# A change to a kernel

A Trainium2 kernel in raw Bass. Each change is traced through the code before it is run; then its result is given, and at the end why.

## The inputs

From the reference program:

~~~python
D_MODEL = 2048
BATCH = 1
SEQ = 1024
DEPTH = 1
CTX_LEN = 256
GRID_W = 64
MIX_WIDTH = D_MODEL
POOL_WIDTH = MIX_WIDTH // 2
SSM_WIDTH = MIX_WIDTH - POOL_WIDTH
POOL_WINDOWS = (2, 4, 8, 16)
POOL_GROUPS = len(POOL_WINDOWS)
POOL_GROUP_W = POOL_WIDTH // POOL_GROUPS
SSM_GROUP_CH = 16
SSM_GROUPS = SSM_WIDTH // SSM_GROUP_CH
SSM_STATE = 64
DT_MIN = 1e-3
DT_MAX = 1e-1
EPS = 1e-6
kernel_name = "hybrid_pool_s5_prefix_dit_block"
_drawn_inputs = setup_inputs
def setup_inputs(seed: int = 0) -> dict:
    key = jax.random.key(seed)
    k = jax.random.split(key, 24)
    nrm = jax.random.normal
    D, G, N, H = D_MODEL, SSM_GROUPS, SSM_STATE, SSM_GROUP_CH
    n_idx = jnp.arange(N, dtype=jnp.float32)
    return {
        "x": nrm(k[0], (BATCH, SEQ, D), jnp.float32),
        "c": nrm(k[1], (BATCH, D), jnp.float32),
        "ctx": nrm(k[2], (BATCH, CTX_LEN, D), jnp.float32),
        "c_ctx": nrm(k[3], (D,), jnp.float32),
        "ada_w": nrm(k[4], (DEPTH, D, 3 * D), jnp.float32) * (0.5 * D ** -0.5),
        "ada_b": 0.01 * nrm(k[5], (DEPTH, 3 * D), jnp.float32),
        "norm_g": 1.0 + 0.01 * nrm(k[6], (DEPTH, D), jnp.float32),
        "in_w": nrm(k[7], (DEPTH, D, 2 * MIX_WIDTH), jnp.float32) * D ** -0.5,
        "pool_w": nrm(k[8], (DEPTH, POOL_GROUPS, POOL_GROUP_W, POOL_GROUP_W), jnp.float32) * POOL_GROUP_W ** -0.5,
        "pool_scale": 1.0 + 0.1 * nrm(k[9], (DEPTH, POOL_WIDTH), jnp.float32),
        "s5_lam_re": -0.5 + 0.01 * nrm(k[10], (DEPTH, 2, G, N), jnp.float32),
        "s5_lam_im": jnp.pi * n_idx + 0.01 * nrm(k[11], (DEPTH, 2, G, N), jnp.float32),
        "s5_log_dt": jax.random.uniform(k[12], (DEPTH, 2, G), jnp.float32,
                                        minval=math.log(DT_MIN), maxval=math.log(DT_MAX)),
        "s5_b_re": nrm(k[13], (DEPTH, 2, G, N, H), jnp.float32) * (2 * H) ** -0.5,
        "s5_b_im": nrm(k[14], (DEPTH, 2, G, N, H), jnp.float32) * (2 * H) ** -0.5,
        "s5_c_re": nrm(k[15], (DEPTH, 2, G, H, N), jnp.float32) * N ** -0.5,
        "s5_c_im": nrm(k[16], (DEPTH, 2, G, H, N), jnp.float32) * N ** -0.5,
        "s5_d": nrm(k[17], (DEPTH, SSM_WIDTH), jnp.float32),
        "glu_w": nrm(k[18], (DEPTH, SSM_WIDTH, 2 * SSM_WIDTH), jnp.float32) * SSM_WIDTH ** -0.5,
        "glu_b": 0.01 * nrm(k[19], (DEPTH, 2 * SSM_WIDTH), jnp.float32),
        "out_w": nrm(k[20], (DEPTH, MIX_WIDTH, D), jnp.float32) * MIX_WIDTH ** -0.5,
        "final_g": 1.0 + 0.01 * nrm(k[21], (D,), jnp.float32),
    }
def setup_inputs(seed=0):
    import zlib
    import numpy as np
    out = dict(_drawn_inputs(seed))
    spreads = {}
    factors = {'ctx': 64.0,
     'c_ctx': 64.0,
     'ada_b': 8.0,
     'norm_g': 31.402,
     'pool_scale': 4.068,
     's5_lam_re': 64.0,
     's5_lam_im': 54.392,
     's5_log_dt': 64.0,
     's5_b_re': 64.0,
     's5_b_im': 64.0,
     's5_c_re': 64.0,
     's5_c_im': 64.0,
     'glu_b': 64.0,
     'final_g': 29.898}
    for name, (base, spread) in spreads.items():
        noise = np.random.default_rng([zlib.crc32(name.encode()), seed]).standard_normal(out[name].shape)
        drawn = base * np.exp(spread * noise) if base else spread * noise
        out[name] = __import__('jax').numpy.asarray(drawn.astype(out[name].dtype))
    for name, factor in factors.items():
        out[name] = (out[name] * factor).astype(out[name].dtype)
    return out
~~~

## The kernel

This version passes the check below. Parts that the changes do not touch are left out, as marked.

~~~python
import math
from contextlib import ExitStack
import numpy as np
import concourse.bass as bass
from concourse import mybir
D = 2048
T = 1024
TC = 256
GW = 64
GR = T // GW
PW = D // 2
SW = D // 2
WINDOWS = (2, 4, 8, 16)
PGW = PW // len(WINDOWS)
SG, SH, SN = 64, 16, 64
KT = D // 128
L = 8
CX, CC = T // L, TC // L
SEQC = CX + CC
# ... lines 20 to 23 left out
NB = 512
LANES = 2 * L - 1
JP = L + 2
V_C, V_CC, V_ADAB, V_NG, V_GLUB, V_PS, V_END = 0, 16, 32, 80, 96, 112, 120
def hybrid_block(nc, x, c, ctx_in, c_ctx, ada_w, ada_b, norm_g, in_w, pool_w, pool_scale,
# ... lines 29 to 33 left out
    ds = bass.ds
    es = ExitStack()
    with es:
# ... lines 37 to 53 left out
        HI, LO, RAW = BASE, BASE + 65536, BASE + 131072
        WHI, WLO = RAW + 8192, RAW + 16384
        SMALL = RAW + 24576
        WK = SMALL + 2528
        def at(name, shape, offset, dt=f32):
            return nc.alloc_sbuf_tensor_at(name, shape, dt, offset=offset)
        act_hi = at("act_hi", [128, KT, T], HI, f32r)
        act_lo = at("act_lo", [128, KT, T], LO, f32r)
# ... lines 62 to 65 left out
        def small(name, shape, dt=f32):
# ... lines 67 to 70 left out
        ident = small("ident", [128, 128])
# ... lines 72 to 80 left out
        modT = at("modT", [128, 2, KT, 2], WK + 51712)
        gmul = at("gmul", [128, KT, 2], WK + 51968)
        ada_buf = [at(f"ada_buf{s}", [128, D], HI + 8192 * s) for s in range(4)]
        x_tile = [at(f"x_tile{s}", [128, D], HI + 32768 + 8192 * s) for s in range(2)]
        xT = at("xT", [128, KT, T], LO)
        cT = at("cT", [128, KT, TC], WK)
        c_lo = at("c_lo", [128, KT, TC], WK, f32r)
        c_hi = at("c_hi", [128, KT, TC], WK + 16384, f32r)
        ust = at("ust", [128, 2, L, XC], WK + 32768)
        vecs = at("vecs", [V_END, 128], WK + 32768)
        d_nat = at("d_nat", [SG, SH], WK + 32768 + 512)
        d_rep = at("d_rep", [SG, L, SH], WK + 32768 + 1024)
        ada_row = at("ada_row", [128, 2, NB], WK + 32768 + 512)
        sq_junk = at("sq_junk", [128, NB], WK + 32768 + 4608 + 5120 + 8192, bf16)
# ... lines 95 to 101 stand in the diff
        dt_col = at("dt_col", [128, 8], SA + 256 * (len(names) + 1))
        dt_bits = at("dt_bits", [128, 1], SA + 256 * (len(names) + 1) + 64, i32)
        pw_ = at("pw", [128, L + 1, 2, SN], SA + 256 * (len(names) + 2))
# ... lines 105 to 114 stand in the diff
        WORK_BYTES = 46464
        assert WK + WORK_BYTES + 8192 <= 229376
        z_st = [at(f"z_st{s}", [128, NB], WK + WORK_BYTES + 2048 * s) for s in range(4)]
        w_ = [WK]
        def work(name, shape):
            t = at(name, shape, w_[0])
            w_[0] += 4 * int(np.prod(shape[1:]))
# ... lines 122 to 126 left out
        H = work("H", [128, GQ, 2, CX])
# ... lines 128 to 130 left out
        BZ = work("BZ", [128, 2, GQ, 2, SH])
        E = work("E", [128, 2, 2, GQ * SN])
        TG = work("TG", [128, 2, 256])
        F = work("F", [128, GQ, 2, JP, SH])
        yst = at("yst", [128, GQ, CX], w_[0])
        strip = work("strip", [SH, GQ, LANES, SH])
        R = work("R", [128, GQ, 2, SEQC])
        TV = work("TV", [128, 2, GQ * JP * SH])
        G = work("G", [128, GQ, 2, SEQC])
# ... lines 140 to 159 left out
        S = {}
        def sm(name):
            if name not in S:
                S[name] = es.enter_context(nc.semaphore(name))
            return S[name]
# ... lines 165 to 169 left out
        ps = es.enter_context(nc.psum_tensor("ps", [128, 8, NB], f32))
        block = es.enter_context(nc.Block())
        PROJ = 12
# ... lines 173 to 182 left out
        def _(sp):
            for v, row, n in vec_src:
                flat = v.rearrange("o (r q) -> (o r) q", q=128) if len(v.shape) == 2 else v.rearrange("(r q) -> r q", q=128)
                sp.dma_start(vecs[row:row + n, :], flat).then_inc(sm("vecs_loaded"), 16)
            sp.dma_start(d_nat[:, :], d_skip.rearrange("o (g h) -> (o g) h", h=SH)).then_inc(sm("d_loaded"), 16)
            def apart(semaphore, value):
                sp.wait_ge(semaphore, value)
                sp.sem_inc(sm("sp_passed"), 1)
# ... lines 191 to 199 stand in the diff
            def raw_free(t):
                apart(sm("w_lo_ready"), t - 1)
            def in_tile(col, a, s):
                sp.dma_start(w_raw[s][:, :].rearrange("p (b n) -> p b n", b=4),
                             in_tiles[:, a, :, ds(col, 256)]).then_inc(sm(f"w_loaded{s}"), 16)
            for j in range(4):
                if j < 2:
                    sp.wait_ge(sm("params_stored"), 16 * 3)
                else:
                    raw_free(T_SSM + j)
                in_tile(PW, j, j % 2)
            with sp.Fori(1, 4) as i:
                for j in range(4):
                    raw_free(i * 4 + (T_SSM + j))
                    in_tile(i * 256 + PW, j, j % 2)
            def proj_tile(i, j):
                raw_free(i * PROJ + (T_Z + j))
                i_, part = i + j // PROJ, j % PROJ // 4
# ... lines 218 to 221 left out
            def load_u(q):
                for g in range(GQ):
                    sp.dma_start(X[:, g, :], u_q[ds(q, 1), :, :, g, :].rearrange("o t h c -> (o t) h c")).then_inc(sm("xq_loaded"), 16)
# ... lines 225 to 231 left out
            def load_c(q):
                sp.dma_start(CQ[:, :, :, :], ctab[:, ds(q * GQ, GQ), :, :]).then_inc(sm("cq_loaded"), 16)
                sp.dma_start(QQ[:, :, :, :], qtab[:, ds(q * GQ, GQ), :, :]).then_inc(sm("cq_loaded"), 16)
            def load_b(q):
                for d_ in range(2):
                    rows = slice(64 * d_, 64 * d_ + 64)
                    sp.dma_start(BZ[rows, d_, :, :, :], btab[rows, ds(q * GQ, GQ), :, :]).then_inc(sm("bz_loaded"), 16)
            y_q = y_scr.rearrange("(q g h) t c -> q t h g c", g=GQ, h=SH)
            def lay_taps(q):
                for t_ in range(L):
                    sp.dma_start(M[SH * t_:SH * (t_ + 1), :, :],
                                 strip[:, :, L - 1 - t_:2 * L - 1 - t_, :].rearrange("p g a b -> p g (a b)")).then_inc(sm("m_loaded"), 16)
# ... lines 244 to 334 left out
            with sp.Fori(0, 4) as i:
                for j, a in enumerate(OUT_ORDER):
                    raw_free(i * 8 + (T_OUT + j))
                    sp.dma_start(w_raw[j % 2][:, :].rearrange("p (b n) -> p b n", b=2),
                                 out_tiles[:, a, :, ds(i * NB, NB)]).then_inc(sm(f"w_loaded{j % 2}"), 16)
# ... lines 340 to 346 left out
        def _(pe):
            pe.sem_inc(sm("y_done"), START["y_done"])
            pe.sem_inc(sm("s_done"), START["s_done"])
            def x_transposes(i, s):
                pe.wait_ge(sm("xn_ready"), i + 1)
                for kb in range(4):
# ... lines 353 to 356 left out
                    for r in range(4):
                        k = 4 * kb + r
                        mm = pe.transpose(ps[:, 2 + b, 128 * r:128 * (r + 1)], x_tile[s][:, 128 * k:128 * (k + 1)], ident[:, :])
                    mm.then_inc(sm(f"tr_done{b}"), 1)
            def ada_matmuls(n, k, piece, s, first, last):
                pe.wait_ge(sm(f"ada_loaded{s}"), 16 * (n // 4 + 1))
                for q in range(4):
                    mm = pe.matmul(ps[32 * q:32 * q + 2, piece, :], cs[:, k, :], ada_buf[s][:, NB * q:NB * (q + 1)],
                                   start=first, stop=last)
                mm.then_inc(sm("ada_used"), 1)
            pe.wait_ge(sm("ident_ready"), 2)
            pe.wait_ge(sm("vecs_loaded"), 16 * len(vec_src))
            pe.transpose(ps[:, 7, 0:V_END], vecs[:, :], ident[0:V_END, 0:V_END]).then_inc(sm("vT_done"), 1)
# ... lines 370 to 404 stand in the diff
            pe.wait_ge(sm("pf_evicted"), 8)
            pe.wait_ge(sm("pbk_evicted"), 8)
            for q in range(4):
                for h in range(2):
                    for r in range(4):
                        mm = pe.matmul(ps[:, 2 + q, (4 * h + r) * 2:(4 * h + r) * 2 + 2],
                                       ada_row[32 * q:32 * q + 2, h, 128 * r:128 * (r + 1)],
                                       ident[32 * q:32 * q + 2, 32 * q:32 * q + 2], start=True, stop=True)
            mm.then_inc(sm("mod_done"), 1)
# ... lines 414 to 419 left out
            def in_tile(t, s, j, g, ctx):
                pe.wait_ge(sm("w_lo_ready"), t + 1)
                for kk in range(4):
                    k = 4 * j + kk
                    if ctx:
                        pe.wait_ge(sm("h_ready"), k + 1)
                        if kk == 0:
                            pe.wait_ge(sm("hc_ready"), j + 1)
                    for m in range(2):
# ... lines 429 to 432 left out
                        for n in range(2):
                            a = (act_hi[:, k, NB * n:NB * (n + 1)], act_lo[:, k, NB * n:NB * (n + 1)])
                            mm = three(2 * m + n, NB, w, a, k == 0, k == KT - 1)
                        if ctx:
                            mm = three(4 + m, TC, w, (c_hi[:, k, :], c_lo[:, k, :]), k == 0, k == KT - 1)
# ... lines 438 to 443 left out
            def ssm_states(q):
# ... lines 445 to 448 left out
                for g in range(GQ):
                    for ri in range(2):
                        for d_, rhs in ((0, X[:, g, 0:SEQC]), (1, X[:, g, XC - 1:CC - 1:-1])):
                            mm = pe.matmul(ps[64 * d_:64 * d_ + 64, 4 + g, ri * SEQC:(ri + 1) * SEQC],
                                           E[:, d_, ri, SN * g:SN * (g + 1)], rhs, start=True, stop=True)
                mm.then_inc(sm("s_done"), 1)
            def ssm_strips(q):
# ... lines 456 to 458 left out
                for g in range(GQ):
                    o_ = LANES * SH * (g % 2)
                    for d_, lo_, j0 in ((1, 0, 2), (0, (L - 1) * SH, 0)):
                        for ri in range(2):
                            mm = pe.matmul(ps[0:SH, 4 + g // 2, o_ + lo_:o_ + lo_ + L * SH], BZ[:, d_, g, ri, :],
# ... lines 464 to 529 left out
            with pe.Fori(0, 4) as i:
                for j, a_ in enumerate(OUT_ORDER):
                    pe.wait_ge(sm("w_lo_ready"), i * 8 + (T_OUT + j + 1))
                    s = j % 2
                    for kk in range(2):
# ... lines 535 to 539 left out
                        for tok in range(8):
# ... lines 541 to 548 left out
                            mm = pe.matmul(ps[:, tok, :], al, wh, start=False, stop=last)
# ... lines 550 to 553 left out
        def _(act):
            act.sem_inc(sm("bank_free0"), START["bank_free0"])
            act.sem_inc(sm("bank_free1"), START["bank_free1"])
            act.sem_inc(sm("strip_evicted"), START["strip_evicted"])
            act.sem_inc(sm("y_evicted"), START["y_evicted"])
            for n in range(4):
                act.sem_inc(sm(f"zst_stored{n}"), START[f"zst_stored{n}"])
            def split_hi(t, s, n_loaded):
                act.wait_ge(sm(f"w_loaded{s}"), n_loaded)
                if not isinstance(t, int) or t >= 2:
                    act.wait_ge(sm("w_used"), t - 1)
                act.activation(w_hi[s][:, :], w_raw[s][:, :], ACT.Copy).then_inc(sm("w_hi_ready"), 1)
# ... lines 566 to 572 left out
            def x_norm(i, s, n_sq, n_ld):
                act.wait_ge(sm(f"xt_loaded{s}"), n_ld)
# ... lines 575 to 579 left out
            def x_evict(i, dst, col):
                for kb in (0, 2):
                    act.wait_ge(sm("tr_done0"), 2 * i + kb // 2 + 1)
                    act.activation(dst[:, 4 * kb:4 * kb + 4, ds(col, 128)],
                                   ps[:, 2, :].rearrange("p (r n) -> p r n", r=4), ACT.Copy).then_inc(sm("tr_evicted0"), 1)
            for s in range(2):
                x_norm(s, s, 4 * s, 16)
# ... lines 587 to 601 stand in the diff
                src = ps[0:64, 4, 0:64 * nb[r]]
                if r < 3:
                    dst = q_st[0:64, :, :, 4 * r:4 * r + nb[r] // 2].rearrange("p g ri j -> p j ri g")
                    src = src.rearrange("p (j ri g) -> p j ri g", ri=2, g=SG)
                    for ri in range(2):
                        e_ = act.activation(dst[:, :, ri, :], src[:, :, ri, :], ACT.Copy)
                elif r < 7:
                    dst = b_st[0:64, :, :, 4 * (r - 3):4 * (r - 3) + 4].rearrange("p g ri h -> p h ri g")
                    src = src.rearrange("p (h ri g) -> p h ri g", ri=2, g=SG)
                    for ri in range(2):
                        e_ = act.activation(dst[:, :, ri, :], src[:, :, ri, :], ACT.Copy)
# ... lines 613 to 619 stand in the diff
            act.wait_ge(sm("pf_evicted"), 8)
            act.wait_ge(sm("pbk_evicted"), 8)
            act.wait_ge(sm("q_zeroed"), 1)
            act.wait_ge(sm("ct_evicted"), 8)
            act.dma_start(qtab, q_st[:, :, :, :]).then_inc(sm("params_stored"), 16)
            act.dma_start(btab, b_st[:, :, :, :]).then_inc(sm("params_stored"), 16)
            act.dma_start(ctab, c_st[:, :, :, :]).then_inc(sm("params_stored"), 16)
            act.wait_ge(sm("ada_used"), 32)
# ... lines 628 to 630 left out
            def h_split(ks):
                with act.Fori(*ks) as k:
                    act.wait_ge(sm("h_scaled"), k + 1)
                    act.activation(act_hi[:, ds(k, 1), :], xT[:, ds(k, 1), :], ACT.Copy).then_inc(sm("h_hi_ready"), 1)
            def u_evict(i):
                act.wait_ge(sm("u_stored"), i * 16)
                for m in range(2):
# ... lines 638 to 644 left out
                    for c0 in (0, SEQC):
                        e_ = act.activation(ust[:, m, :, c0:c0 + CC],
                                            ps[:, 4 + m, 0:TC].rearrange("p (c t) -> p t c", t=L), ACT.Copy)
                    e_.then_inc(sm(f"bank_free{m}"), 1)
                act.wait_ge(*past("bank_free1", i + 1))
                act.dma_start(u_scr.rearrange("(a m p) t c -> p a m (t c)", m=2, p=128)[:, ds(i, 1), :, :].rearrange("p o m f -> p (o m) f"),
                              ust[:, :, :, :].rearrange("p m t c -> p m (t c)")).then_inc(sm("u_stored"), 16)
            split_hi(0, 0, 16)
            split_hi(1, 1, 16)
# ... lines 654 to 665 stand in the diff
                tiles(T_SSM, 4, i, (1, 2, 3, 4))
                u_evict(i)
            def evict_store(i, sub):
                func = ACT.Silu if sub < 2 else ACT.Copy
                for m in range(2):
# ... lines 671 to 674 left out
                    for n in range(2):
# ... lines 676 to 679 left out
                        if sub < 2:
                            dst = z_scr.rearrange("(a s m p) t -> p a s m t", s=2, m=2, p=128)[:, ds(i, 1), sub, m, NB * n:NB * (n + 1)]
                        else:
                            dst = up_scr.rearrange("(a m p) t -> p a m t", m=2, p=128)[:, ds(i, 1), m, NB * n:NB * (n + 1)]
                        act.dma_start(dst, z_st[row][:, :].unsqueeze(1)).then_inc(sm(f"zst_stored{row}"), 16)
                    act.sem_inc(sm(f"bank_free{m}"), 1)
            def taps(q):
                act.wait_ge(sm("strip_done"), q + 1)
                act.wait_ge(*past("yst_stored", q * 64))
                act.activation(strip[:, :, :, :].rearrange("p (b g) a c -> p b (g a c)", b=2),
                               ps[0:SH, 4:6, 0:2 * LANES * SH], ACT.Copy).then_inc(sm("strip_evicted"), 1)
# ... lines 691 to 763 left out
            for tok in range(0, 8, 2):
                act.activation(yfin[tok // 4][:, tok % 4, :], yfin[tok // 4][:, tok % 4, :], ACT.Copy,
                               scale=rsq[:, 2, tok:tok + 1]).then_inc(sm("out_a_ready"), 1)
        @block.vector
        def _(dve):
# ... lines 769 to 775 left out
            def link(ins):
                chained[0] += 1
                ins.then_inc(sm("dve_chain"), 1)
                dve.wait_ge(sm("dve_chain"), chained[1] + chained[0])
# ... lines 780 to 793 left out
            TT, TS, STT = dve.tensor_tensor, dve.tensor_scalar, dve.scalar_tensor_tensor
# ... lines 795 to 801 left out
            dve.tensor_copy(d_rep[:, :, :], d_nat[:, :].unsqueeze(1).broadcast_to([SG, L, SH])).then_inc(sm("d_rep_ready"), 1)
# ... lines 803 to 807 left out
            dve.tensor_copy(dT[:, :], ps[:, 6, 0:SG]).then_inc(sm("dT_ready"), 1)
            def x_scale(i, s):
# ... lines 810 to 813 left out
                TS(x_tile[s][:, :], x_tile[s][:, :], rs[:, 2:3], None, ALU.mult).then_inc(sm("xn_ready"), 1)
            def x_evict(i, dst, col):
                for kb in (1, 3):
                    dve.wait_ge(sm("tr_done1"), 2 * i + kb // 2 + 1)
                    dve.tensor_copy(dst[:, 4 * kb:4 * kb + 4, ds(col, 128)],
                                    ps[:, 3, :].rearrange("p (r n) -> p r n", r=4)).then_inc(sm("tr_evicted1"), 1)
# ... lines 820 to 905 stand in the diff
            nb = [8, 8, 2] + [8] * 4 + [3]
            for r in range(8):
                dve.wait_ge(sm("pt_done"), r + 1)
                src = ps[64:128, 5, 0:64 * nb[r]]
                if r < 3:
                    src = src.rearrange("p (j ri g) -> p j ri g", ri=2, g=SG)
                    n_, top = nb[r] // 2, L + 1 - 4 * r
                    dst = q_st[64:128, :, :, top:(top - n_ if top - n_ >= 0 else None):-1].rearrange("p g ri j -> p j ri g")
                    for ri in range(2):
                        e_ = dve.tensor_copy(dst[:, :, ri, :], src[:, :, ri, :])
                elif r < 7:
                    dst = b_st[64:128, :, :, 4 * (r - 3):4 * (r - 3) + 4].rearrange("p g ri h -> p h ri g")
                    src = src.rearrange("p (h ri g) -> p h ri g", ri=2, g=SG)
                    for ri in range(2):
                        e_ = dve.tensor_copy(dst[:, :, ri, :], src[:, :, ri, :])
# ... lines 921 to 930 stand in the diff
                        vT[:, V_ADAB:V_ADAB + 32].rearrange("p (h k) -> p h k", h=2)[:, :, 4 * q:4 * q + 4].unsqueeze(3)
                        .broadcast_to([128, 2, 4, 2]), ALU.add)
            link(e_)
            dve.sem_inc(sm("mod_evicted"), 1)
            link(STT(gmul[:, :, :], modT[:, 1, :, :], 1.0, vT[:, V_NG:V_NG + 16].unsqueeze(2).broadcast_to([128, KT, 2]),
                     ALU.add, ALU.mult))
            def split_lo(t, s):
                dve.wait_ge(sm("w_hi_ready"), t + 1)
                TT(w_lo[s][:, :], w_raw[s][:, :], w_hi[s][:, :].bitcast(f32), ALU.subtract).then_inc(sm("w_lo_ready"), 1)
# ... lines 940 to 966 stand in the diff
                tiles(T_SSM, 4, i, (1, 2, 3, 4))
            dve.wait_ge(sm("w_used"), T_Z)
            dve.wait_ge(sm("u_stored"), 16 * 4)
            link(dve.memset(BZ[0:64, 1, :, :, :], 0.0))
            link(dve.memset(BZ[64:128, 0, :, :, :], 0.0))
            dve.sem_inc(sm("bz_zeroed"), 1)
            def c_powers(q):
# ... lines 974 to 984 left out
                dve.sem_inc(sm("f_ready"), 1)
            def recurrence(q):
                dve.wait_ge(sm("r_ready"), q + 1)
                dve.wait_ge(*past("s_done", q + 1))
                for r in range(2):
                    src = ps[:, 4 + 2 * r:6 + 2 * r, 0:2 * SEQC].rearrange("p g (ri c) -> p g ri c", ri=2)
# ... lines 991 to 996 left out
                dve.sem_inc(sm("s_read"), 1)
# ... lines 998 to 1002 left out
            def states(q):
                for r in range(2):
                    gs = slice(2 * r, 2 * r + 2)
                    src = G[:, gs, :, CC - 1:SEQC - 1]
# ... lines 1007 to 1132 left out
            dve.sem_inc(sm("rs_ready"), 1)
            for tok in range(8):
                if tok % 2 == 1:
                    TS(yfin[tok // 4][:, tok % 4, :], yfin[tok // 4][:, tok % 4, :], rsq[:, 2, tok:tok + 1], None, ALU.mult) \
                        .then_inc(sm("out_v_ready"), 1)
                STT(yb[:, tok, :], yb[:, tok, :], rsq[:, 2, tok:tok + 1], fg_bc[:, 3 * NB:], ALU.mult, ALU.mult) \
# ... lines 1139 to 1145 stand in the diff
                ins.then_inc(sm("gp_chain"), 1)
                gp.wait_ge(sm("gp_chain"), chained[1] + chained[0])
            class repeat:
                def __init__(self, lo, hi, per):
                    self.lo, self.hi, self.per, self.f = lo, hi, per, gp.Fori(lo, hi)
# ... lines 1151 to 1159 left out
            gp.memset(ident[:, :], 0.0).then_inc(sm("ident_ready"), 1)
            gp.wait_ge(sm("ident_ready"), 1)
            gp.affine_select(out=ident[:, :], in_=ident[:, :], compare_op=ALU.not_equal, fill=1.0, base=0,
                             pattern=[[-1, 128]], channel_multiplier=1).then_inc(sm("ident_ready"), 1)
# ... lines 1164 to 1182 stand in the diff
                    src = pw_[rows, 0:L, :, :] if d_ == 1 else pw_[rows, L - 1::-1, :, :]
                    for ri in range(2):
                        gp.dma_start(p_scr[:, d_, :, ri, g, :], src[:, :, ri, :]).then_inc(sm("p_stored"), 16)
# ... lines 1186 to 1195 stand in the diff
            link(gp.memset(R[:, :, 0, 0], 1.0))
            link(gp.memset(R[:, :, 1, 0], 0.0))
            spans = [(0, 1, 1), (0, 2, 2), (0, 4, 4), (0, 8, 8), (0, 16, 16), (0, 32, 32), (0, 64, 32), (32, 64, 32),
                     (0, 128, SEQC - 1 - 128)]
            with repeat(0, NQ, 16 + 1 + 4 * len(spans)) as q:
                for d_ in range(2):
                    gp.wait_ge(sm("ptab_loaded"), q * 64 + 32 * (d_ + 1))
# ... lines 1203 to 1211 left out
                    gp.sem_inc(sm("e_ready"), 1)
                gp.wait_ge(*past("hs_ready", q))
                link(gp.tensor_copy(R[:, :, :, 1], wT[:, 0:2, ds(q * GQ, GQ)].rearrange("p w g -> p g w")))
                for s0, m, n in spans:
                    src = R[:, :, :, s0 + 1:s0 + n + 1]
# ... lines 1217 to 1219 left out
                    o_ = slice(m + s0 + 1, m + s0 + 1 + n)
                    link(TT(R[:, :, 0, o_], t0[:, :, 0, :], t1[:, :, 1, :], ALU.subtract))
                    link(TT(R[:, :, 1, o_], t0[:, :, 1, :], t1[:, :, 0, :], ALU.add))
                gp.sem_inc(sm("r_ready"), 1)
# ... lines 1224 to 1233 left out
            for g, w in enumerate(WINDOWS):
# ... lines 1235 to 1240 left out
                for m in range(2):
# ... lines 1242 to 1245 left out
                    d_, n = 1, rows
# ... lines 1247 to 1338 left out
    for i, (shape, dtype) in enumerate(_OUTS):
# ... lines 1340 to 1344 left out
~~~

## The check

Each version is built for the chip and then run in the instruction-level simulator with its race detector on. The run must end, and the outputs must be finite and agree with the reference within bounds. A version can fail by a data race, a semaphore race, a deadlock, NaN or inf, wrong values, a read of memory that it has not written, or a refusal by the build. The simulator fills memory that was never written with NaN and refuses most reads of bytes that still belong to an earlier tile. The race detector takes semaphore waits and drains, with what follows from them, as order. Queue order serves between TensorE's matmuls and transposes, except in the row-tile case below; on another engine it does not order a compute instruction's write after an earlier compute instruction's read, whatever the distance. It also counts as data races, when nothing orders them, two engines on one PSUM bank and 32-partition quadrant, reads included; two matmuls from different row tiles of one tiling mode into one bank and quadrant; and two Pool instructions in which different Q7 cores both read or both write the same 16 partitions, the cores being counted from each operand's start partition. A wait on an engine's compute instruction covers its earlier compute instructions. Most reads of SBUF or PSUM bytes last written under another tensor's name are refused, padding included.

## Change 1, to the kernel above

~~~diff
--- before.py
+++ after.py
@@ -95,7 +95,7 @@
         SA, SB = HI + 49152, RAW
         pp = {}
         names = ["lre", "lim", "zr", "zi", "n", "t", "r", "p", "e", "y", "sh", "s1", "cm", "inv", "t2", "t3",
-                 "kr", "ki", "y8", "wr", "wi", "r8"]
+                 "kr", "ki", "y8", "wr", "wi", "r8", "step"]
         for i, n_ in enumerate(names):
             pp[n_] = at(f"p_{n_}", [128, SN], SA + 256 * i)
         e_bits = at("e_bits", [128, SN], SA + 256 * len(names), i32)
@@ -105,10 +105,10 @@
         ptmp = at("ptmp", [128, 2, 4, 2, SN], SA + 256 * (len(names) + 2) + 4608)
         assert 256 * (len(names) + 2) + 4608 + 4096 <= 16384
         b_nat = at("b_nat", [128, 2, SN, SH], SB)
-        b_bar = at("b_bar", [128, SH, 2, SN], SB + 8192)
-        b_tmp = at("b_tmp", [128, 2, SH, SN], SB + 16384)
-        c_nat = at("c_nat", [128, 8, 3, 2, SN], SB)
-        c_st = at("c_st", [128, SG, 3, SH], SB + 12288)
+        b_bar = at("b_bar", [128, SH, 2, SN], SB + 16384)
+        b_tmp = at("b_tmp", [128, 2, SH, SN], SB + 8192)
+        c_nat = at("c_nat", [128, 8, 3, 2, SN], WK + 16384)
+        c_st = at("c_st", [128, SG, 3, SH], SB)
         q_st = at("q_st", [128, SG, 2, JP], WK + 32768 + 4608)
         b_st = at("b_st", [128, SG, 2, SH], WK + 32768 + 4608 + 5120)
         assert WK + 32768 + 4608 + 5120 + 8192 <= 229368
@@ -191,9 +191,19 @@
             def ada_load(k, piece, s, buf=ada_buf):
                 sp.dma_start(buf[s][:, :].unsqueeze(1), ada_rows[:, ds(k, 1), piece * D:(piece + 1) * D]) \
                     .then_inc(sm(f"ada_loaded{s}"), 16)
-            for s in range(4):
-                ada_load(s // 2, s % 2, s)
-            with sp.Fori(1, 8) as i:
+            for s in range(2):
+                sp.dma_start(x_tile[s][:, :], ctx_in[0, 128 * s:128 * (s + 1), :]).then_inc(sm(f"xt_loaded{s}"), 16)
+                ada_load(s, 0, 2 * s)
+                ada_load(s, 1, 2 * s + 1)
+            with sp.Fori(1, 5) as i:
+                for s in range(4):
+                    if s % 2 == 0:
+                        sp.wait_ge(sm("tr_done0"), i * 4 + (s - 2))
+                        apart(sm("tr_done1"), i * 4 + (s - 2))
+                        sp.dma_start(x_tile[s // 2][:, :], x[0, ds(i * 256 + (64 * s - 256), 128), :]).then_inc(sm(f"xt_loaded{s // 2}"), 16)
+                    apart(sm("ada_used"), i * 4 + (s - 3))
+                    ada_load(i * 2 + s // 2, s % 2, s)
+            with sp.Fori(5, 8) as i:
                 for s in range(4):
                     apart(sm("ada_used"), i * 4 + (s - 3))
                     ada_load(i * 2 + s // 2, s % 2, s)
@@ -370,35 +380,34 @@
             pe.wait_ge(sm("d_rep_ready"), 1)
             pe.transpose(ps[:, 6, 0:SG], d_rep[:, :, :].rearrange("g t h -> g (t h)"), ident[0:SG, 0:SG]).then_inc(sm("vT_done"), 1)
             pe.wait_ge(sm("cs_ready"), 1)
+            blocks = [pw_[:, j, ri, :] for j in range(L + 1) for ri in range(2)]
+            blocks += [b_bar[:, h, ri, :] for h in range(SH) for ri in range(2)]
+            blocks += [pp[w][:, :] for w in ("wr", "wi", "r8")]
+            rounds = [blocks[0:8], blocks[8:16], blocks[16:18]] + [blocks[18 + 8 * r:26 + 8 * r] for r in range(4)] + [blocks[50:53]]
             for n in range(32):
                 ada_matmuls(n, n // 2, n % 2, n % 4, n < 2, n >= 30)
                 if n % 2 == 1 and n // 2 < 10:
                     x_transposes(n // 2, (n // 2) % 2)
-                if n == 21:
-                    pe.wait_ge(sm("pw_ready"), 1)
-                    blocks = [pw_[:, j, ri, :] for j in range(L + 1) for ri in range(2)]
-                    blocks += [b_bar[:, h, ri, :] for h in range(SH) for ri in range(2)]
-                    blocks += [pp[w][:, :] for w in ("wr", "wi", "r8")]
-                    rounds = [blocks[0:8], blocks[8:16], blocks[16:18]] + [blocks[18 + 8 * r:26 + 8 * r] for r in range(4)] + [blocks[50:53]]
-                    for r, blk in enumerate(rounds):
-                        if r > 0:
-                            pe.wait_ge(sm("pf_evicted"), r)
-                            pe.wait_ge(sm("pbk_evicted"), r)
-                        for i_, src in enumerate(blk):
-                            for d_ in range(2):
-                                lo_ = 64 * d_
-                                mm = pe.matmul(ps[lo_:lo_ + 64, 4 + d_, 64 * i_:64 * i_ + 64], src[lo_:lo_ + 64, :],
-                                               ident[lo_:lo_ + 64, lo_:lo_ + 64], start=True, stop=True)
-                        mm.then_inc(sm("pt_done"), 1)
-                if n == 27:
-                    pe.wait_ge(sm("c_ready"), 1)
-                    for oc in range(8):
-                        if oc > 0:
-                            pe.wait_ge(sm("ct_evicted"), oc)
-                        for e in range(3):
-                            mm = pe.transpose(ps[:, 6, 128 * e:128 * (e + 1)],
-                                              c_nat[:, oc, e, :, :].rearrange("p d n -> p (d n)"), ident[:, :])
-                        mm.then_inc(sm("ct_done"), 1)
+                if 21 < n < 30:
+                    r = n - 22
+                    if r == 0:
+                        pe.wait_ge(sm("pw_ready"), 1)
+                        pe.wait_ge(sm("c_ready"), 1)
+                    else:
+                        pe.wait_ge(sm("pf_evicted"), r)
+                        pe.wait_ge(sm("pbk_evicted"), r)
+                    for i_, src in enumerate(rounds[r]):
+                        for d_ in range(2):
+                            lo_ = 64 * d_
+                            mm = pe.matmul(ps[lo_:lo_ + 64, 4 + d_, 64 * i_:64 * i_ + 64], src[lo_:lo_ + 64, :],
+                                           ident[lo_:lo_ + 64, lo_:lo_ + 64], start=True, stop=True)
+                    mm.then_inc(sm("pt_done"), 1)
+                    if r > 0:
+                        pe.wait_ge(sm("ct_evicted"), r)
+                    for e in range(3):
+                        mm = pe.transpose(ps[:, 6, 128 * e:128 * (e + 1)],
+                                          c_nat[:, r, e, :, :].rearrange("p d n -> p (d n)"), ident[:, :])
+                    mm.then_inc(sm("ct_done"), 1)
             pe.wait_ge(sm("ada_row_ready"), 1)
             pe.wait_ge(sm("tr_evicted0"), 20)
             pe.wait_ge(sm("tr_evicted1"), 20)
@@ -587,15 +596,16 @@
             for s in range(2):
                 x_evict(s, cT, 128 * s)
                 x_norm(2 + s, s, 8 + 4 * s, 32)
+            for n_, (dst, src, scale) in enumerate((("sh", "y", 0.5), ("s1", "y", 1.0), ("wi", "y8", 1.0), ("wr", "y8", 0.5))):
+                act.wait_ge(sm("y_reduced"), 1 if src == "y" else 2)
+                act.activation(pp[dst][:, :], pp[src][:, :], ACT.Sin, scale=scale).then_inc(sm("sin_done"), 1)
             with act.Fori(0, 3) as i:
                 for s in range(2):
                     x_evict(i * 2 + (2 + s), xT, i * 256 + 128 * s)
                     x_norm(i * 2 + (4 + s), s, i * 8 + (16 + 4 * s), i * 16 + 48)
             for s in range(2):
                 x_evict(8 + s, xT, 768 + 128 * s)
-            for n_, (dst, src, scale) in enumerate((("sh", "y", 0.5), ("s1", "y", 1.0), ("wi", "y8", 1.0), ("wr", "y8", 0.5))):
-                act.wait_ge(sm("y_reduced"), 1 if src == "y" else 2)
-                act.activation(pp[dst][:, :], pp[src][:, :], ACT.Sin, scale=scale).then_inc(sm("sin_done"), 1)
+            act.wait_ge(sm("pw_ready"), 1)
             nb = [8, 8, 2] + [8] * 4 + [3]
             for r in range(8):
                 act.wait_ge(sm("pt_done"), r + 1)
@@ -613,7 +623,7 @@
                 else:
                     e_ = act.activation(wT[0:64, :, :].rearrange("p w g -> p (w g)"), src, ACT.Copy)
                 e_.then_inc(sm("pf_evicted"), 1)
-            for oc in range(8):
+                oc = r
                 act.wait_ge(sm("ct_done"), oc + 1)
                 act.activation(c_st[:, 8 * oc:8 * oc + 8, :, :].rearrange("p g e h -> p e g h"),
                                ps[:, 6, 0:384].rearrange("p (e g h) -> p e g h", e=3, g=8), ACT.Copy).then_inc(sm("ct_evicted"), 1)
@@ -654,12 +664,9 @@
             for j in range(4):
                 act.wait_ge(sm("hc_scaled"), 4 * (j + 1))
                 act.activation(c_hi[:, 4 * j:4 * j + 4, :], cT[:, 4 * j:4 * j + 4, :], ACT.Copy).then_inc(sm("hc_hi_ready"), 1)
-            h_split((0, 8))
-            split_hi(2, 0, 32)
-            h_split((8, 12))
-            split_hi(3, 1, 32)
-            h_split((12, 16))
-            split_hi(4, 0, 48)
+                h_split((4 * j, 4 * j + 4))
+                if j > 0:
+                    split_hi(j + 1, (j + 1) % 2, 32 if j < 3 else 48)
             act.wait_ge(sm("tabs_free"), 1)
             u_evict(0)
             with act.Fori(1, 4) as i:
@@ -820,86 +827,12 @@
             for s in range(2):
                 x_scale(s, s)
                 x_evict(s, cT, 128 * s)
+            dve.wait_ge(sm("norm_ready"), 1)
+            dve.reciprocal(pp["inv"][:, :], pp["t"][:, :]).then_inc(sm("inv_ready"), 1)
             with repeat(1, 5, 2 * 12) as i:
                 for s in range(2):
                     x_scale(i * 2 + s, s)
                     x_evict(i * 2 + s, xT, i * 256 + (128 * s - 256))
-            P = {n_: t[:, :] for n_, t in pp.items()}
-            def exp(dst, x_, n_, r_, p_, bits):
-                MAGIC = 12582912.0
-                link(TS(r_, x_, -88.0, 89.0, ALU.max, ALU.min))
-                link(TS(n_, r_, 1.0 / math.log(2.0), MAGIC, ALU.mult, ALU.add))
-                link(TS(n_, n_, MAGIC, None, ALU.subtract))
-                link(STT(r_, n_, -0.693359375, r_, ALU.mult, ALU.add))
-                link(STT(r_, n_, 2.12194440e-4, r_, ALU.mult, ALU.add))
-                link(TS(p_, r_, 1.0 / 5040, None, ALU.mult))
-                for k in (720, 120, 24, 6, 2, 1):
-                    link(STT(p_, p_, 1.0 / k, r_, ALU.add, ALU.mult))
-                link(TS(bits, n_, 127.0, 8388608.0, ALU.add, ALU.mult))
-                link(STT(dst, p_, 1.0, bits.bitcast(f32), ALU.add, ALU.mult))
-            def reduce_angle(dst, x_, n_):
-                MAGIC = 12582912.0
-                link(TS(n_, x_, 1.0 / (2 * math.pi), MAGIC, ALU.mult, ALU.add))
-                link(TS(n_, n_, MAGIC, None, ALU.subtract))
-                c1 = 6.28125
-                c2 = float(np.float32(np.floor((2 * math.pi - c1) * 2 ** 21) / 2 ** 21))
-                c3 = 2 * math.pi - c1 - c2
-                link(STT(dst, n_, -c1, x_, ALU.mult, ALU.add))
-                link(STT(dst, n_, -c2, dst, ALU.mult, ALU.add))
-                link(STT(dst, n_, -c3, dst, ALU.mult, ALU.add))
-                return TS(dst, dst, -math.pi, math.pi, ALU.max, ALU.min)
-            dve.wait_ge(sm("lam_loaded"), 16 * 3)
-            col = lambda i_: dt_col[:, i_:i_ + 1]
-            exp(col(4), col(0), col(1), col(2), col(3), dt_bits[:, :])
-            link(TS(P["zr"], P["lre"], col(4), None, ALU.mult))
-            link(TS(P["zi"], P["lim"], col(4), None, ALU.mult))
-            link(reduce_angle(P["y"], P["zi"], P["n"]))
-            dve.sem_inc(sm("y_reduced"), 1)
-            link(TS(P["t"], P["y"], 8.0, None, ALU.mult))
-            link(reduce_angle(P["y8"], P["t"], P["n"]))
-            dve.sem_inc(sm("y_reduced"), 1)
-            exp(P["e"], P["zr"], P["n"], P["r"], P["p"], e_bits[:, :])
-            link(TT(P["r8"], P["e"], P["e"], ALU.mult))
-            link(TT(P["r8"], P["r8"], P["r8"], ALU.mult))
-            link(TT(P["r8"], P["r8"], P["r8"], ALU.mult))
-            dve.wait_ge(sm("sin_done"), 4)
-            link(STT(P["cm"], P["sh"], -2.0, P["sh"], ALU.mult, ALU.mult))
-            link(STT(P["t"], P["wr"], -2.0, P["wr"], ALU.mult, ALU.mult))
-            link(TS(P["wr"], P["t"], 1.0, None, ALU.add))
-            link(TS(P["wi"], P["wi"], -1.0, None, ALU.mult))
-            a_r, a_i = pw_[:, 1, 0, :], pw_[:, 1, 1, :]
-            link(TT(P["t"], P["e"], P["cm"], ALU.mult))
-            link(STT(P["t2"], P["e"], -1.0, P["t"], ALU.add, ALU.add))
-            link(TT(a_r, P["t"], P["e"], ALU.add))
-            link(TT(a_i, P["e"], P["s1"], ALU.mult))
-            link(TT(P["t"], P["lre"], P["lre"], ALU.mult))
-            link(TT(P["t3"], P["lim"], P["lim"], ALU.mult))
-            link(TT(P["t"], P["t"], P["t3"], ALU.add))
-            link(dve.reciprocal(P["inv"], P["t"]))
-            link(TT(P["kr"], P["t2"], P["lre"], ALU.mult))
-            link(TT(P["t"], a_i, P["lim"], ALU.mult))
-            link(TT(P["kr"], P["kr"], P["t"], ALU.add))
-            link(TT(P["kr"], P["kr"], P["inv"], ALU.mult))
-            link(TT(P["ki"], a_i, P["lre"], ALU.mult))
-            link(TT(P["t"], P["t2"], P["lim"], ALU.mult))
-            link(TT(P["ki"], P["ki"], P["t"], ALU.subtract))
-            link(TT(P["ki"], P["ki"], P["inv"], ALU.mult))
-            dve.memset(pw_[:, 0, 0, :], 1.0)
-            dve.memset(pw_[:, 0, 1, :], 0.0)
-            for m in (1, 2, 4):
-                src = pw_[:, 1:m + 1, :, :]
-                link(TT(ptmp[:, 0, 0:m, :, :], src, pw_[:, m:m + 1, 0:1, :].broadcast_to([128, m, 2, SN]), ALU.mult))
-                link(TT(ptmp[:, 1, 0:m, :, :], src, pw_[:, m:m + 1, 1:2, :].broadcast_to([128, m, 2, SN]), ALU.mult))
-                link(TT(pw_[:, m + 1:2 * m + 1, 0, :], ptmp[:, 0, 0:m, 0, :], ptmp[:, 1, 0:m, 1, :], ALU.subtract))
-                link(TT(pw_[:, m + 1:2 * m + 1, 1, :], ptmp[:, 0, 0:m, 1, :], ptmp[:, 1, 0:m, 0, :], ALU.add))
-            dve.wait_ge(sm("b_loaded"), 32)
-            br_, bi_ = (b_nat[:, i_, :, :].rearrange("p n h -> p h n") for i_ in range(2))
-            kr_, ki_ = (P[n_].unsqueeze(1).broadcast_to([128, SH, SN]) for n_ in ("kr", "ki"))
-            for o_, (u0, v0), (u1, v1), op in ((0, (br_, kr_), (bi_, ki_), ALU.subtract), (1, (bi_, kr_), (br_, ki_), ALU.add)):
-                link(TT(b_tmp[:, 0, :, :], u0, v0, ALU.mult))
-                link(TT(b_tmp[:, 1, :, :], u1, v1, ALU.mult))
-                link(TT(b_bar[:, :, o_, :], b_tmp[:, 0, :, :], b_tmp[:, 1, :, :], op))
-            dve.sem_inc(sm("pw_ready"), 1)
             link(dve.memset(q_st[0:64, :, :, JP - 1], 0.0))
             link(dve.memset(q_st[64:128, :, :, 0], 0.0))
             dve.sem_inc(sm("q_zeroed"), 1)
@@ -921,10 +854,6 @@
                 else:
                     e_ = dve.tensor_copy(wT[64:128, :, :].rearrange("p w g -> p (w g)"), src)
                 e_.then_inc(sm("pbk_evicted"), 1)
-            dve.wait_ge(sm("c_loaded"), 64)
-            link(TS(c_nat[:, :, 1, :, :], c_nat[:, :, 1, :, :], -1.0, None, ALU.mult))
-            link(TS(c_nat[:, :, 2, :, :], c_nat[:, :, 0, :, :], -1.0, None, ALU.mult))
-            dve.sem_inc(sm("c_ready"), 1)
             dve.wait_ge(sm("mod_done"), 1)
             for q in range(4):
                 e_ = TT(modT[:, :, 4 * q:4 * q + 4, :], ps[:, 2 + q, 0:16].rearrange("p (h r v) -> p h r v", h=2, r=4),
@@ -940,27 +869,28 @@
             def tiles(base, per, i, js):
                 for j in js:
                     split_lo(i * per + (base + j), (base + j) % 2)
-            def h_split(lo_, hi_):
-                with dve.Fori(lo_, hi_) as k:
-                    TS(xT[:, ds(k, 1), :], xT[:, ds(k, 1), :], gmul[:, ds(k, 1), 0], modT[:, 0, ds(k, 1), 0],
-                       ALU.mult, ALU.add).then_inc(sm("h_scaled"), 1)
-                    dve.wait_ge(sm("h_hi_ready"), k + 1)
-                    TT(act_lo[:, ds(k, 1), :], xT[:, ds(k, 1), :], act_hi[:, ds(k, 1), :].bitcast(f32), ALU.subtract) \
-                        .then_inc(sm("h_ready"), 1)
+            def h_scale(k):
+                TS(xT[:, ds(k, 1), :], xT[:, ds(k, 1), :], gmul[:, ds(k, 1), 0], modT[:, 0, ds(k, 1), 0],
+                   ALU.mult, ALU.add).then_inc(sm("h_scaled"), 1)
+            def h_lo(k):
+                dve.wait_ge(sm("h_hi_ready"), k + 1)
+                TT(act_lo[:, ds(k, 1), :], xT[:, ds(k, 1), :], act_hi[:, ds(k, 1), :].bitcast(f32), ALU.subtract) \
+                    .then_inc(sm("h_ready"), 1)
             split_lo(0, 0)
             split_lo(1, 1)
-            for k in range(KT):
-                TS(cT[:, k, :], cT[:, k, :], gmul[:, k, 1:2], modT[:, 0, k, 1:2], ALU.mult, ALU.add).then_inc(sm("hc_scaled"), 1)
             for j in range(4):
+                for k in range(4 * j, 4 * j + 4):
+                    TS(cT[:, k, :], cT[:, k, :], gmul[:, k, 1:2], modT[:, 0, k, 1:2], ALU.mult, ALU.add).then_inc(sm("hc_scaled"), 1)
+                h_scale(4 * j)
                 dve.wait_ge(sm("hc_hi_ready"), j + 1)
                 TT(c_lo[:, 4 * j:4 * j + 4, :], cT[:, 4 * j:4 * j + 4, :], c_hi[:, 4 * j:4 * j + 4, :].bitcast(f32), ALU.subtract) \
                     .then_inc(sm("hc_ready"), 1)
-            h_split(0, 8)
-            split_lo(2, 0)
-            h_split(8, 12)
-            split_lo(3, 1)
-            h_split(12, 16)
-            split_lo(4, 0)
+                with dve.Fori(4 * j, 4 * j + 3) as k:
+                    h_scale(k + 1)
+                    h_lo(k)
+                h_lo(4 * j + 3)
+                if j > 0:
+                    split_lo(j + 1, (j + 1) % 2)
             dve.wait_ge(sm("params_stored"), 48)
             dve.sem_inc(sm("tabs_free"), 1)
             with dve.Fori(1, 4) as i:
@@ -1139,7 +1069,7 @@
                     .then_inc(sm("out_b_ready"), 1)
         @block.gpsimd
         def _(gp):
-            TT = gp.tensor_tensor
+            TT, TS = gp.tensor_tensor, gp.tensor_scalar
             chained = [0, 0]
             def link(ins):
                 chained[0] += 1
@@ -1164,19 +1094,99 @@
             def apart(semaphore, value):
                 gp.wait_ge(semaphore, value)
                 gp.sem_inc(sm("gp_passed"), 1)
-            for s in range(2):
-                gp.dma_start(x_tile[s][:, :], ctx_in[0, 128 * s:128 * (s + 1), :]).then_inc(sm(f"xt_loaded{s}"), 16)
-            with gp.Fori(0, 4) as i:
-                for s in range(2):
-                    gp.wait_ge(sm("tr_done0"), i * 4 + 2 * s + 2)
-                    apart(sm("tr_done1"), i * 4 + 2 * s + 2)
-                    gp.dma_start(x_tile[s][:, :], x[0, ds(i * 256 + 128 * s, 128), :]).then_inc(sm(f"xt_loaded{s}"), 16)
             gp.dma_start(pp["lre"][:, :], lam_re.rearrange("o d g n -> (o d g) n")).then_inc(sm("lam_loaded"), 16)
             gp.dma_start(pp["lim"][:, :], lam_im.rearrange("o d g n -> (o d g) n")).then_inc(sm("lam_loaded"), 16)
             gp.dma_start(dt_col[:, 0:1], log_dt.rearrange("o d (g u) -> (o d g) u", u=1)).then_inc(sm("lam_loaded"), 16)
             for ri, b_ in enumerate((b_re, b_im)):
                 gp.dma_start(b_nat[:, ri, :, :], b_.rearrange("o d g n h -> (o d g) n h")).then_inc(sm("b_loaded"), 16)
-            gp.wait_ge(sm("pw_ready"), 1)
+            for ri, c_ in enumerate((c_re, c_im)):
+                for d_ in range(2):
+                    gp.dma_start(c_nat[:, :, ri, d_, :], c_[0, d_].rearrange("(oc g) h n -> (g h) oc n", g=8)).then_inc(sm("c_loaded"), 16)
+            P = {n_: t[:, :] for n_, t in pp.items()}
+            def STT(dst, in0, scalar, in1, op0, op1):
+                step = pp["step"][:, 0:dst.shape[-1]]
+                link(TS(step, in0, scalar, None, op0))
+                return TT(dst, step, in1, op1)
+            def exp(dst, x_, n_, r_, p_, bits):
+                MAGIC = 12582912.0
+                link(TS(r_, x_, -88.0, 89.0, ALU.max, ALU.min))
+                link(TS(n_, r_, 1.0 / math.log(2.0), MAGIC, ALU.mult, ALU.add))
+                link(TS(n_, n_, MAGIC, None, ALU.subtract))
+                link(STT(r_, n_, -0.693359375, r_, ALU.mult, ALU.add))
+                link(STT(r_, n_, 2.12194440e-4, r_, ALU.mult, ALU.add))
+                link(TS(p_, r_, 1.0 / 5040, None, ALU.mult))
+                for k in (720, 120, 24, 6, 2, 1):
+                    link(STT(p_, p_, 1.0 / k, r_, ALU.add, ALU.mult))
+                link(TS(bits, n_, 127.0, 8388608.0, ALU.add, ALU.mult))
+                link(STT(dst, p_, 1.0, bits.bitcast(f32), ALU.add, ALU.mult))
+            def reduce_angle(dst, x_, n_):
+                MAGIC = 12582912.0
+                link(TS(n_, x_, 1.0 / (2 * math.pi), MAGIC, ALU.mult, ALU.add))
+                link(TS(n_, n_, MAGIC, None, ALU.subtract))
+                c1 = 6.28125
+                c2 = float(np.float32(np.floor((2 * math.pi - c1) * 2 ** 21) / 2 ** 21))
+                c3 = 2 * math.pi - c1 - c2
+                link(STT(dst, n_, -c1, x_, ALU.mult, ALU.add))
+                link(STT(dst, n_, -c2, dst, ALU.mult, ALU.add))
+                link(STT(dst, n_, -c3, dst, ALU.mult, ALU.add))
+                return TS(dst, dst, -math.pi, math.pi, ALU.max, ALU.min)
+            gp.wait_ge(sm("lam_loaded"), 16 * 3)
+            link(TT(P["t"], P["lre"], P["lre"], ALU.mult))
+            link(TT(P["t3"], P["lim"], P["lim"], ALU.mult))
+            link(TT(P["t"], P["t"], P["t3"], ALU.add))
+            gp.sem_inc(sm("norm_ready"), 1)
+            gp.wait_ge(sm("inv_ready"), 1)
+            col = lambda i_: dt_col[:, i_:i_ + 1]
+            exp(col(4), col(0), col(1), col(2), col(3), dt_bits[:, :])
+            link(TS(P["zr"], P["lre"], col(4), None, ALU.mult))
+            link(TS(P["zi"], P["lim"], col(4), None, ALU.mult))
+            link(reduce_angle(P["y"], P["zi"], P["n"]))
+            gp.sem_inc(sm("y_reduced"), 1)
+            link(TS(P["t"], P["y"], 8.0, None, ALU.mult))
+            link(reduce_angle(P["y8"], P["t"], P["n"]))
+            gp.sem_inc(sm("y_reduced"), 1)
+            exp(P["e"], P["zr"], P["n"], P["r"], P["p"], e_bits[:, :])
+            link(TT(P["r8"], P["e"], P["e"], ALU.mult))
+            link(TT(P["r8"], P["r8"], P["r8"], ALU.mult))
+            link(TT(P["r8"], P["r8"], P["r8"], ALU.mult))
+            gp.wait_ge(sm("sin_done"), 4)
+            link(STT(P["cm"], P["sh"], -2.0, P["sh"], ALU.mult, ALU.mult))
+            link(STT(P["t"], P["wr"], -2.0, P["wr"], ALU.mult, ALU.mult))
+            link(TS(P["wr"], P["t"], 1.0, None, ALU.add))
+            link(TS(P["wi"], P["wi"], -1.0, None, ALU.mult))
+            a_r, a_i = pw_[:, 1, 0, :], pw_[:, 1, 1, :]
+            link(TT(P["t"], P["e"], P["cm"], ALU.mult))
+            link(STT(P["t2"], P["e"], -1.0, P["t"], ALU.add, ALU.add))
+            link(TT(a_r, P["t"], P["e"], ALU.add))
+            link(TT(a_i, P["e"], P["s1"], ALU.mult))
+            link(TT(P["kr"], P["t2"], P["lre"], ALU.mult))
+            link(TT(P["t"], a_i, P["lim"], ALU.mult))
+            link(TT(P["kr"], P["kr"], P["t"], ALU.add))
+            link(TT(P["kr"], P["kr"], P["inv"], ALU.mult))
+            link(TT(P["ki"], a_i, P["lre"], ALU.mult))
+            link(TT(P["t"], P["t2"], P["lim"], ALU.mult))
+            link(TT(P["ki"], P["ki"], P["t"], ALU.subtract))
+            link(TT(P["ki"], P["ki"], P["inv"], ALU.mult))
+            gp.memset(pw_[:, 0, 0, :], 1.0)
+            gp.memset(pw_[:, 0, 1, :], 0.0)
+            for m in (1, 2, 4):
+                src = pw_[:, 1:m + 1, :, :]
+                link(TT(ptmp[:, 0, 0:m, :, :], src, pw_[:, m:m + 1, 0:1, :].broadcast_to([128, m, 2, SN]), ALU.mult))
+                link(TT(ptmp[:, 1, 0:m, :, :], src, pw_[:, m:m + 1, 1:2, :].broadcast_to([128, m, 2, SN]), ALU.mult))
+                link(TT(pw_[:, m + 1:2 * m + 1, 0, :], ptmp[:, 0, 0:m, 0, :], ptmp[:, 1, 0:m, 1, :], ALU.subtract))
+                link(TT(pw_[:, m + 1:2 * m + 1, 1, :], ptmp[:, 0, 0:m, 1, :], ptmp[:, 1, 0:m, 0, :], ALU.add))
+            gp.wait_ge(sm("b_loaded"), 32)
+            br_, bi_ = (b_nat[:, i_, :, :].rearrange("p n h -> p h n") for i_ in range(2))
+            kr_, ki_ = (P[n_].unsqueeze(1).broadcast_to([128, SH, SN]) for n_ in ("kr", "ki"))
+            for o_, (u0, v0), (u1, v1), op in ((0, (br_, kr_), (bi_, ki_), ALU.subtract), (1, (bi_, kr_), (br_, ki_), ALU.add)):
+                link(TT(b_tmp[:, 0, :, :], u0, v0, ALU.mult))
+                link(TT(b_tmp[:, 1, :, :], u1, v1, ALU.mult))
+                link(TT(b_bar[:, :, o_, :], b_tmp[:, 0, :, :], b_tmp[:, 1, :, :], op))
+            gp.sem_inc(sm("pw_ready"), 1)
+            gp.wait_ge(sm("c_loaded"), 64)
+            link(TS(c_nat[:, :, 1, :, :], c_nat[:, :, 1, :, :], -1.0, None, ALU.mult))
+            link(TS(c_nat[:, :, 2, :, :], c_nat[:, :, 0, :, :], -1.0, None, ALU.mult))
+            gp.sem_inc(sm("c_ready"), 1)
             for d_ in range(2):
                 for g in range(GQ):
                     rows = slice(64 * d_ + g, 64 * d_ + 64, GQ)
@@ -1186,10 +1196,6 @@
                     gp.dma_start(b_scr[:, d_, :, :, g, :].rearrange("q h ri n -> q (h ri) n"),
                                  b_bar[rows, :, :, :].rearrange("p h ri n -> p (h ri) n")).then_inc(sm("p_stored"), 16)
             gp.wait_ge(sm("p_stored"), 16 * 24)
-            gp.wait_ge(sm("pt_done"), 8)
-            for ri, c_ in enumerate((c_re, c_im)):
-                for d_ in range(2):
-                    gp.dma_start(c_nat[:, :, ri, d_, :], c_[0, d_].rearrange("(oc g) h n -> (g h) oc n", g=8)).then_inc(sm("c_loaded"), 16)
             gp.wait_ge(sm("w_used"), T_Z)
             gp.wait_ge(sm("u_stored"), 16 * 4)
             gp.wait_ge(sm("bz_zeroed"), 1)
~~~

### Trace

1. Hunks in order.
 - Names gain "step", so `names` goes 22 to 23 and the columns after it shift.
 - `b_bar` moves to SB+16384, `b_tmp` to SB+8192, `c_nat` to WK+16384 and `c_st` to SB.
 - SP takes over the x and ctx loads (`xt_loaded`, `tr_done`), with `Fori(1,5)` followed by `Fori(5,8)`.
 - PE spreads eight rounds over n = 22..29, using banks 4, 5 and 6 (`pt_done`, `ct_done`).
 - ACT runs the sines earlier, adds a `pw_ready` wait, and evicts `ct` beside `pf`.
 - ACT's `h_split` is interleaved by fours.
 - DVE loses the parameter block and `c_ready`, and gains one reciprocal (`norm_ready`, `inv_ready`).
 - DVE's h work becomes `h_scale` and `h_lo`.
 - Pool gains the parameter block and a two-instruction `STT`. The c loads move to its start, and its `pt_done` wait disappears.

2. Space. The SA assert gives 256*25+4608+4096 = 15104, below 16384. `b_nat` is 2*64*16*4 = 8192 bytes, RAW..+8192. `b_tmp` takes RAW+8192..16384. `b_bar` takes RAW+16384..24576, which ends at SMALL. `c_nat` is 8*3*2*64*4 = 12288 bytes, WK+16384..28672, clear of `vecs` at WK+32768 and of `cT`. `c_st` is also 12288 bytes, over `b_nat` and the first 4096 bytes of `b_tmp`.

3. Does `c_st` overwrite `b_nat` or `b_tmp` while Pool reads them? ACT now has `act.wait_ge(sm("pw_ready"), 1)` ahead of the eviction loop. Pool raises it after the last linked b_bar instruction. That wait orders them.

4. SP loads of x. At i=1, s=0, SP waits for both `tr_done` at 2, which tile 0 gives at n=1, and loads rows 256-256 = 0. At s=2 it waits for 4 and loads rows 128. At i=4, s=2, it waits for 16, so tile 7 is through, and loads row 1024+128-256 = 896. Could it cycle? Tile 2 is transposed at n=5, which needs ada loads 4 and 5, issued at i=1 with `ada_used` at 1 and 2. For i=2, s=0, `tr_done` must reach 6, and loads up to 7 are already out. No cycle forms, and each slot has one load in flight.

5. ACT and DVE early waits. DVE waits for `norm_ready`, which needs only lambda loads on Pool. Pool waits for `inv_ready`, raised after DVE's x_evict 0 and 1. Those need PE n=1 and 3, which need ada loads 0..3. ACT's sines wait for `y_reduced`, which follows `inv_ready`; ACT before them needs `xt_loaded` 32 from step 4. Pool's `sin_done` 4 follows. Everything advances.

6. Pool arithmetic. Every `STT` caller links the returned TT, and the inner TS is linked, so `step` is not rewritten before its read has been waited for. For `dt_col` the slice is `step[:, 0:1]`. `step` is written by TS before TT reads it. All operands are in SBUF, which matters because the PSUM page bars GpSimd there. All operands start at partition 0, so each core keeps its own partitions. The `pw_` memsets precede linked instructions on which later waits rest.

7. PSUM. Bank 6 held `dT` input, read by DVE's tensor_copy to `dT`. `pw_ready` no longer comes from DVE, so does anything order that read before PE's c transposes? PE waited for `xn_ready` from `x_scale`, later on DVE than the copy, so yes. For r > 0, bank 6 waits for `ct_evicted` r, and banks 4 and 5 wait for `pf_evicted` and `pbk_evicted` r. At r=7 the counts are 7, each raised in round 6. The counts total 8, as the stores expect.

8. c data. The four c loads raise `c_loaded` to 64, and Pool's TS writes planes 1 and 2 before `c_ready`. PE waits for `c_ready` at n=22. `c_hi` overwrites `c_nat` later on ACT, after ACT has seen all eight `ct_done`. Closed.

9. h work. DVE issues `h_scale(4j)`, then for k=4j..4j+2 `h_scale(k+1)` and `h_lo(k)`, then `h_lo(4j+3)`. ACT's `h_split` waits for `h_scaled` k+1. For j=0 the scales are 1..4, matched by `h_hi_ready` 1..4. ACT's split_hi(2,0,32) comes after its h_split(4,8), and DVE's split_lo(2) after h_lo(7), so the orders agree and there is no deadlock.

10. Which waits went with removed blocks? Earlier, Pool ran `gp.wait_ge(sm("p_stored"), 16 * 24)` and only then started the c loads. `c_loaded`, `c_ready`, `ct_done`, `ct_evicted` and `params_stored` all followed from it, so every later weight tile was ordered after the p_scr and b_scr stores. Now the c loads precede the stores, and after the `p_stored` wait Pool goes to `w_used` T_Z. Does another path remain?

11. Who reads `b_bar` last? `gp.dma_start(b_scr[...], b_bar[rows, ...])`, eight of the 24 stores, issued after `c_ready`. Their completion shows only in `p_stored`. Who overwrites those bytes? `w_lo` lies at WLO = RAW+16384 (each raw tile is 4*256 fp32 = 4096 bytes, two slots 8192), exactly `b_bar`'s new range. `split_lo(0, 0)` waits for `w_hi_ready` 1. ACT raises that after `w_loaded0` 16, and SP loads that tile after `params_stored` 48. ACT issues those stores after `pf_evicted`, `pbk_evicted`, `q_zeroed` and `ct_evicted`, all 8. None includes `p_stored`. PE's reads of `b_bar` are covered by `pt_done`, but the DMA reads are not.

12. Could Pool's program order help? `c_ready` is raised before the stores are issued, and no printed wait ahead of `split_lo(0, 0)` takes a later Pool increment. The DMA page says only the full completion count shows that a transfer is done, so even issue would be insufficient. The SP lines from the ada loop to the first in_tile are printed without a `p_stored` wait. ACT lines 628 to 630 and the w_ declarations are left out, and nothing printed suggests such a wait there.

13. The same hole reaches `pw_`. The p_scr stores read SA, within HI+49152..65536, and ACT's `h_split((12, 16))` writes `act_hi` blocks 12..15 over those bytes with no `p_stored` behind it. That is a second unordered pair, met later.

14. Weighing. The loops, counts, bank use and Pool arithmetic hold. The fault is the lost `p_stored` ordering: the write of `w_lo[0]` by DVE against the DMA reads of `b_bar`, followed by `act_hi` against `pw_`. The detector judges by waits, so the lack of order counts on every schedule, even where the stores happen to end early. The forecast is a data race.

Verdict before the run: it fails with a data race (chance of passing: 7 in 100).

### Result

The version failed with a data race.

~~~text
RaceCondition: Single-core race (core 0)
WRITE(w_lo0_55) without proper synchronization with prior op READ(b_bar_114) that updates p_stored to 48, but this WRITE only waited on p_stored >= 0. The prior op is SDMA packets on SWDGE queue 0 (qPoolDynamic) engines 0,1,2,3,4,5,6,7,8,9,10,11,12,13,14,15 (#11 on engine 0).
Prior Instruction I-7345 :  PL DMACopy out=[dt.float32@b_scr_set:[[16384, 16], [256, 32], [1, 64]]] in=[dt.float32@b_bar_114_set:[[8192, 16], [64, 32], [1, 64]]] queue=qPoolDynamic mode=Copy oob_is_err=True cce_op=AluOpType.bypass single_packet=False ant_dge_precooked=False  update:S[p_stored]+=16
Current Instruction I-5632 : DVE TensorTensor wait:S[w_hi_ready]>=1 out=[dt.float32r@w_lo0_55_set:[[1024, 128], [1, 1024]]] in=[dt.float32@w_raw0_51_set:[[1024, 128], [1, 1024]], dt.float32@w_hi0_53_set:[[1024, 128], [1, 1024]]] op=AluOpType.subtract  update:S[w_lo_ready]++1
~~~

## Trying a fix

Steps 10 and 11 found it: the message's READ(b_bar_114) is an I-7345 store to b_scr raising p_stored to 48, and its WRITE is split_lo(0, 0), I-5632, waiting only on w_hi_ready. Step 13's pw_ pair needs the same p_stored count of 384 before act_hi is written.

~~~diff
--- before.py
+++ after.py
@@ -632,4 +632,5 @@
             act.wait_ge(sm("q_zeroed"), 1)
             act.wait_ge(sm("ct_evicted"), 8)
+            act.wait_ge(sm("p_stored"), 16 * 24)
             act.dma_start(qtab, q_st[:, :, :, :]).then_inc(sm("params_stored"), 16)
             act.dma_start(btab, b_st[:, :, :, :]).then_inc(sm("params_stored"), 16)
~~~

ACT now passes p_stored at 384 before it issues the stores that raise params_stored to 48. SP's first weight load, w_hi_ready and DVE's w_lo write follow from that, and ACT's own later act_hi writes stand behind the wait, so both pairs close. Pool's 24 stores need c_ready but nothing that ACT does after this point, so no cycle forms. No space changes. The remaining risk is a fault hidden behind the first, perhaps in a left-out line. Chance of passing: 86 in 100.

The patched version passed the check.

The pass confirms the lost `p_stored` order; the patched version was not run on a chip. The patch cures the fault: ACT waits for all 384 increments. It gives up the overlap of the `qtab`, `btab` and `ctab` stores with Pool's, more than the two pairs need; the same wait placed just before ACT's `split_hi(0, 0, 16)` would also precede both overwrites. No run reported the `pw_` pair, so that half is not shown separately.

## Why change 1 failed

The rule that decides the case is that a compute engine may overwrite the source of a DMA only once it is ordered after that DMA's completion, as by a wait, its own or one it follows, on that DMA's full completion count. It comes from the DMA page of the Trainium skill, and the check takes such waits as order.

Before the change, Pool waited for `p_stored` at 384 and only then loaded `c_nat`, so the chain through `c_loaded` to the first weight tile carried that order. The chip has no order here either: a late store would put weight residues into `b_scr` (not run).

The trace in hindsight. The forecast was right, and steps 10 to 12 decided it by following what the removed order had protected. One slip is in step 11, which lists `q_zeroed` among the waits that are "all 8": the code waits for `q_zeroed` at 1 and for the other three at 8. Placing `w_lo` at `WLO` rested on a left-out declaration, and step 12 left lines 628 to 630 of ACT open; the failing run settles both for the reported pair. Step 13's second pair, `pw_` against `act_hi`, is likely real but was not reported. The patched version orders it as well, because ACT itself waits for `p_stored` before every `h_split`.

To carry over. When an instruction moves ahead of a completion wait, list every later writer that reached its order through that instruction, and check that each still follows the full count of the DMAs reading its bytes.
